# A change to a kernel

A Trainium2 kernel in raw Bass. Each change is traced through the code before it is run; then its result is given, and at the end why.

## The inputs

From the reference program:

~~~python
D_MODEL = 1024
BATCH = 1
SEQ = 512
DEPTH = 1
GRID_W = 64
N_MEM = 256
D_HYENA = 512
HYENA_GROUPS = 8
HYENA_ORDER = 2
SHORT_CONV = 3
FILTER_BANDS = 16
FILTER_EMB = 1 + 2 * FILTER_BANDS
FILTER_FF = 64
DECAY_TARGET = 1e-2
FAST_DECAY_PCT = 0.3
SLOW_DECAY_PCT = 1.5
N_Q_HEADS = 8
N_KV_HEADS = 2
HEAD_DIM = 64
D_ATTN = N_Q_HEADS * HEAD_DIM
D_KV = N_KV_HEADS * HEAD_DIM
Q_BLOCK = 128
ROPE_THETA = 10000.0
D_MIX = D_HYENA + D_ATTN
D_IN = (HYENA_ORDER + 1) * D_HYENA + D_ATTN + 2 * D_KV
MEM_HEADS = 4
MEM_HEAD_DIM = 128
D_MEM_ATTN = MEM_HEADS * MEM_HEAD_DIM
N_GROUPS = 4
EXPERTS_PER_GROUP = 4
N_EXPERTS = N_GROUPS * EXPERTS_PER_GROUP
TOP_K = 2
D_EXPERT = 512
EPS = 1e-6
kernel_name = 'hybrid_hyena_gqa_hmoe_encoder'
~~~

The reference program's inputs, by name, type and shape:

~~~text
x: float32 [1, 512, 1024]
mem: float32 [1, 256, 1024]
norm_mix: float32 [1, 1024]
w_in: float32 [1, 1024, 2304]
hyena_short_w: float32 [1, 3, 1536]
hyena_short_b: float32 [1, 1536]
filt_w1: float32 [1, 33, 64]
filt_b1: float32 [1, 64]
filt_w2: float32 [1, 64, 64]
filt_b2: float32 [1, 64]
filt_w3: float32 [1, 64, 2048]
filt_sin_freq: float32 [1, 2, 64]
hyena_skip: float32 [1, 2, 512]
attn_q_norm: float32 [1, 64]
attn_k_norm: float32 [1, 64]
out_norm_hyena: float32 [1, 512]
out_norm_attn: float32 [1, 512]
w_out: float32 [1, 1024, 1024]
norm_xattn: float32 [1, 1024]
norm_mem: float32 [1, 1024]
w_q_mem: float32 [1, 1024, 512]
w_k_mem: float32 [1, 1024, 512]
w_v_mem: float32 [1, 1024, 512]
mem_q_norm: float32 [1, 128]
mem_k_norm: float32 [1, 128]
w_o_mem: float32 [1, 512, 1024]
norm_moe: float32 [1, 1024]
w_router_grp: float32 [1, 1024, 4]
b_router_grp: float32 [1, 4]
w_router_exp: float32 [1, 1024, 16]
b_router_exp: float32 [1, 16]
w_gate: float32 [1, 16, 1024, 512]
w_up: float32 [1, 16, 1024, 512]
w_down: float32 [1, 16, 512, 1024]
~~~

## The kernel

This version passes the check below. Parts that the changes do not touch are left out, as marked.

~~~python
from contextlib import ExitStack
import numpy as np
import concourse.bass as bass
from concourse import mybir
F32 = mybir.dt.float32
F32R = mybir.dt.float32r
I32 = mybir.dt.int32
ALU = mybir.AluOpType
ACT = mybir.ActivationFunctionType
AX = mybir.AxisListType
P = 128
T, D = 512, 1024
TT, KT = T // P, D // P
NM = 256
MT = NM // P
CH = 512
CT = CH // P
HALF = T // 2
NQ, NKV, HD = 8, 2, 64
MH, MHD = 4, 128
# ... lines 21 to 23 left out
FB, FF = 33, 64
EPS = 1e-6
NB = 28
MAXB = 24
SPARE = 2 * T
# ... lines 29 to 36 left out
COLS = {}
_at = 0
for _name, _n in (("norm_mix", KT), ("norm_xattn", KT), ("norm_mem", KT), ("norm_moe", KT),
                  ("short_w", 3 * 12), ("short_b", 12), ("skip", 2 * CT), ("hyena_norm", CT),
                  ("attn_norm", CT), ("b1", 1), ("b2", 1), ("freq", 2), ("gmq", 1), ("not_first", 1), ("spare", 1), ("token", TT)):
    COLS[_name] = _at
    _at += _n
NCOLS = _at
# ... lines 45 to 51 left out
HR_STEPS = [HR_STEP + 3 * c for c in range(CT)]
def psum_jobs():
    jobs = [("mlp", 0)] + [("memT", j) for j in range(KT // 2)] + [("mlp", 1)]
    def filt(o, tiles):
        return [("filt", o, t, way) for t in tiles for way in range(2)]
    def spec(o, f):
# ... lines 58 to 66 stand in the diff
        jobs += [("inv", o, c) for c in range(CT)]
    jobs += [("mkT", j) for j in range(2)]
    jobs += [("qT", h) for h in range(NQ)] + [("kT", j) for j in range(2 * NKV)] + [("hn",)]
    n = TT * NQ
    jobs += [("S", s) for s in range(AHEAD)]
    for s in range(-2, n):
        if s >= 0 and s % NQ == 0:
            jobs += [("O", s // NQ)]
        if s + 2 + AHEAD < n:
            jobs += [("S", s + 2 + AHEAD)]
        if s + 2 < n:
            jobs += [("PT", s + 2)]
        if s in HR_STEPS:
            jobs += [("hr", HR_STEPS.index(s))]
    jobs += [("yT", k) for k in range(CT)]
    jobs += [("wout", h, i) for h in range(2) for i in range(TT)]
    jobs += [("hT", 1, k) for k in range(KT)]
    jobs += [("mq", i) for i in range(TT)] + [("mqT", h) for h in range(MH)]
    n = TT * 2
    jobs += [("MS", s) for s in range(MAHEAD)]
    for s in range(n):
        if s + MAHEAD < n:
            jobs += [("MS", s + MAHEAD)]
        jobs += [("MPT", s)]
    jobs += [("mo", h) for h in range(MH)]
    jobs += [("wom", h, i) for h in range(2) for i in range(TT)]
    jobs += [("hT", 2, k) for k in range(KT)]
    jobs += [("router",), ("count",), ("records",)]
    return jobs
def build(nc, a, out, xn_dram, y_dram):
    with ExitStack() as ctx:
        base = nc.sbuf_base + (-nc.sbuf_base) % 64
        used = []
        def at(name, kb, shape, dt=F32):
            return nc.alloc_sbuf_tensor_at(name, shape, dt, offset=base + int(kb * KB))
# ... lines 102 to 105 left out
        sum_diff1 = at("sum_diff1", 24, [P, 2, 4, CH])
        qkv = at("qkv", 24, [P, TT, 768])
        rope_tmp = at("rope_tmp", 36, [P, 640])
        mk = at("mk", 40, [P, MT, 512])
        mv = at("mv", 44, [P, MT, 512])
        hT_hi = at("hT_hi", 48, [P, KT, T], F32R)
        hT_lo = at("hT_lo", 64, [P, KT, T], F32R)
# ... lines 113 to 126 stand in the diff
        spec = at("spec", 120, [P, 2, 2, 4, CH])
        decay = at("decay", 152, [P, 4, CH])
        zt = at("zt", 152, [P, 4, CH])
        q_sq = at("q_sq", 152, [P, TT, 512])
# ... lines 131 to 144 stand in the diff
        qT = at("qT", 104, [P, NQ, T], F32R)
        kT = at("kT", 88, [P, NKV, 2, T], F32R)
        v_hi = at("v_hi", 192, [P, TT, NKV * HD], F32R)
        v_lo = at("v_lo", 194, [P, TT, NKV * HD], F32R)
        mkT = at("mkT", 168, [P, MH, NM])
        x2 = at("x2", 120, [P, TT, D])
        yT_hi = at("yT_hi", 136, [P, KT, T], F32R)
        yT_lo = at("yT_lo", 64, [P, KT, T], F32R)
        att = at("att", 152, [P, TT, 512])
        pr = at("pr", 48, [P, NPR, T])
        pT_hi = at("pT_hi", 56, [P, NPR, T], F32R)
        pT_lo = at("pT_lo", 72, [P, NPR, T], F32R)
        att_sq = at("att_sq", 172, [P, 512])
        inv_wide = at("inv_wide", 176, [P, TT, CT, 2, HD])
        o_sq = at("o_sq", 184, [P, TT, 512])
        y_sq = at("y_sq", 176, [P, CT, CH])
        xn = at("xn", 80, [P, TT, D])
        mq = at("mq", 152, [P, TT, 512])
        mqT = at("mqT", 160, [P, MH, T])
        mpT = at("mpT", 176, [P, MH, MT, T])
        moT_hi = at("moT_hi", 104, [P, MH, T], F32R)
        moT_lo = at("moT_lo", 112, [P, MH, T], F32R)
# ... lines 167 to 170 left out
        hgT_hi = at("hgT_hi", 144, [P, KT * P], F32R)
        hgT_lo = at("hgT_lo", 148, [P, KT * P], F32R)
# ... lines 173 to 185 left out
        wr = at("wr", 187, [P, KT, NG + NE])
# ... lines 187 to 189 left out
        cols = at("cols", 196, [P, NCOLS])
# ... lines 191 to 193 left out
        ones = at("ones", 201.5, [P, P])
        blk = at("blk", 202, [P, P])
        tri = at("tri", 202.5, [P, P])
        small = at("small", 203, [P, 400])
        banks = [ctx.enter_context(nc.psum_tensor(f"bank{b}", [P, 512], F32)) for b in range(8)]
        def sem(name):
            return ctx.enter_context(nc.semaphore(name))
        jobs = psum_jobs()
        number, place, uses = {}, {}, [0] * 8
        turn, first_s = 0, jobs.index(("S", 0))
        last_s = max(n for n, j in enumerate(jobs) if j[0] == "PT")
        for n, j in enumerate(jobs):
# ... lines 206 to 215 left out
        def bank(job):
            return banks[place[job][0]]
        def wait_filled(eng, job):
            eng.wait_ge(filled, number[job] + 1)
        def free(ins, job):
            ins.then_inc(freed[place[job][0]], 1)
        def wait_freed(eng, job):
            eng.wait_ge(freed[place[job][0]], place[job][1] + 1)
# ... lines 224 to 227 left out
        ld = {k: sem(f"ld_{k}") for k in ("x", "mem", "cols", "rows", "rope", "ident", "mats", "iota", "w12", "w3", "zemb", "decay",
                                          "dft", "idft", "x2", "g_moe", "wr")}
        ld_back = [sem(f"rows_back{i}") for i in range(TT)]
        ring_ld = [sem(f"ring_ld{s}") for s in range(NSLOT)]
        s_wh = sem("weight_hi_ready")
        s_wl = sem("weight_lo_ready")
        ring_used = sem("ring_used")
        s_hi = sem("hi_ready")
# ... lines 236 to 245 stand in the diff
        s_b = sem("fwd_diff_ready")
        s_pb = sem("prod_b_ready")
        s_ab = sem("prod_used")
        s_z = sem("z_ready")
        s_sq = sem("square_done")
# ... lines 251 to 253 left out
        s_abs = sem("filt_abs_ready")
# ... lines 255 to 308 left out
        def col(name, i=0, n=P):
            c = COLS[name] + i
            return cols[0:n, c:c + 1]
# ... lines 312 to 343 left out
        splits = [("memT", j) for j in range(KT // 2)] + [("hT", 0, k) for k in range(KT)]
        splits += [("yT", k) for k in range(CT)] + [("hT", 1, k) for k in range(KT)] + [("mo", h) for h in range(MH)]
# ... lines 346 to 352 left out
        def _(sp_):
# ... lines 354 to 357 left out
            sp_.dma_start(cols[:], a["cols"]).then_inc(ld["cols"], 16)
            sp_.dma_start(zemb[:], a["zemb"]).then_inc(ld["zemb"], 16)
            sp_.dma_start(w1[:], a["filt_w1"][0]).then_inc(ld["w12"], 16)
            sp_.dma_start(w2[:], a["filt_w2"][0]).then_inc(ld["w12"], 16)
            x_src = a["x"][0].rearrange("(i p) d -> p i d", p=P)
            sp_.dma_start(ident[:], a["mats"][:, 0, :]).then_inc(ld["ident"], 16)
            sp_.dma_start(mem_raw[:], a["mem"][0].rearrange("(j p) d -> p j d", p=P)).then_inc(ld["mem"], 16)
            for n in range(NSLOT):
# ... lines 366 to 372 stand in the diff
            load_piece(NSLOT)
            sp_.dma_start(dft[:], a["dft"]).then_inc(ld["dft"], 16)
            sp_.dma_start(rows[:], a["rows"]).then_inc(ld["rows"], 16)
            sp_.dma_start(rope[:], a["rope"]).then_inc(ld["rope"], 16)
            sp_.dma_start(idft[:], a["idft"]).then_inc(ld["idft"], 16)
            for n in range(NSLOT + 1, len(pieces)):
                load_piece(n)
                if n == last_piece["kv"] + NSLOT:
                    wait_freed(sp_, ("inv", 1, CT - 1))
                    sp_.wait_ge(s_z, 2 * CT)
                    for i in range(TT):
                        sp_.dma_start(x2[:, i, :], x_src[:, i, :]).then_inc(ld["x2"], 16)
# ... lines 385 to 391 left out
            sp_.dma_start(wr[:], a["w_router"]).then_inc(ld["wr"], 16)
            sp_.dma_start(iota[:], a["iota"]).then_inc(ld["iota"], 16)
            sp_.dma_start(g_moe[:], a["g_moe"]).then_inc(ld["g_moe"], 16)
# ... lines 395 to 423 left out
            for i in range(TT):
                for r in range(2):
                    sp_.dma_start(y_back[:, r, i, :], y_dram[r * T + i * P:r * T + (i + 1) * P, :])\
# ... lines 427 to 430 left out
            sp_.wait_ge(s_out, 16 * TT)
        @block.gpsimd
        def _(pool):
            steps = [0]
            def link(ins):
# ... lines 436 to 461 stand in the diff
                    for c in range(4):
                        wait_freed(pool, ("fwd", o, f, c))
                    if n:
                        pool.wait_ge(s_ab, n)
                    pool.tensor_tensor(ab[:, 0, :], ep[:, 0, :], ep[:, 2, :], ALU.add)
                    pool.tensor_tensor(ab[:, 1, :], ep[:, 1, :], ep[:, 3, :], ALU.add).then_inc(s_a, 1)
                    pool.wait_ge(s_a, n + 1)
                    pool.wait_ge(s_b, n + 1)
                    kre, kim = spec[:, o, f, 2, :], spec[:, o, f, 3, :]
                    pool.tensor_tensor(ep[:, 1, :], ab[:, 2, :], kre, ALU.mult)
                    pool.tensor_tensor(ep[:, 3, :], ab[:, 3, :], kim, ALU.mult)
# ... lines 473 to 526 left out
        def _(act):
            steps = [0]
            def link(ins):
                steps[0] += 1
                ins.then_inc(achain, 1)
                act.wait_ge(achain, steps[0])
            def sine(j, dst):
                act.wait_ge(s_arg, j + 1)
                act.activation(dst[:], mlp_arg[:], ACT.Sin).then_inc(s_sin, 1)
            fb_flat = at("junk", 192, [P, D])[:]
            eps = small[:, 395:396]
            def rms(src, first, n, count):
# ... lines 539 to 542 left out
                act.activation(small[:, 16 + first:16 + first + n], small[:, first:first + n], ACT.Sqrt,
                               bias=eps, scale=1.0 / D).then_inc(s_rms, 1)
            act.wait_ge(ld["cols"], 16)
            link(act.activation(eps, col("token"), ACT.Copy, scale=0.0, bias=EPS))
            def abs_pair(o, t):
                wait_freed(act, ("filt", o, t, 0))
# ... lines 549 to 555 stand in the diff
                               scale=1.0 / width).then_inc(s_hrms, 1)
            def weight_hi(lo, n):
                for m in range(lo, lo + n):
                    act.wait_ge(ring_ld[m % NSLOT], 16 * (m // NSLOT + 1))
                    if m >= NSLOT:
                        wait_used(act, m - NSLOT)
                    act.activation(w_hi[m % NSLOT][:], w_raw[m % NSLOT][:], ACT.Copy).then_inc(s_wh, 1)
            def split_hi(job, dst, scale=1.0):
                wait_filled(act, job)
                act.activation(dst, bank(job)[:], ACT.Copy, scale=scale).then_inc(s_hi, 1)
            def centre_tap(lo):
                for c in range(lo, lo + 4):
                    job = ("u", c)
                    wait_filled(act, job)
                    act.activation(u[:, c, :].rearrange("p (two m) -> p two m", two=2),
                                   bank(job)[:].rearrange("p (m two) -> p two m", two=2), ACT.Identity,
                                   bias=col("short_b", c), scale=col("short_w", 12 + c)).then_inc(s_conv, 1)
            def evac(key, n, dst, scale=None):
                for j in range(n):
                    wait_filled(act, (key, j))
                    out_ = dst(j)
                    by = 1.0 if scale is None else small[:, scale + j:scale + j + 1]
                    free(act.activation(out_, bank((key, j))[:, 0:out_.shape[1]], ACT.Copy, scale=by), (key, j))
            def evac_z(o):
                for k in range(4):
                    job = ("zT", o, k)
                    wait_filled(act, job)
                    if o == 0 and k == 0:
                        wait_freed(act, ("filt", 1, 3, 1))
                    if o == 1 and k == 0:
                        wait_filled(act, ("fwd", 0, 1, 3))
                    free(act.activation(zt[:, k, :], bank(job)[:], ACT.Copy), job)
            def evac_fwd(o):
                for f in range(2):
                    for c in range(4):
                        job = ("fwd", o, f, c)
                        wait_filled(act, job)
                        if c == 0:
                            if o == 0 and f == 0:
                                act.wait_ge(s_kab, 4)
                            else:
                                act.wait_ge(s_ab, 2 * o + f)
                        free(act.activation(ep[:, c, :], bank(job)[:], ACT.Copy), job)
            for j in range(KT // 2):
                job = ("memT", j)
                wait_filled(act, job)
                for c in range(2):
                    k = 2 * j + c
                    ins = act.activation(memT_hi[:, k, :], bank(job)[:, c * NM:(c + 1) * NM], ACT.Copy, scale=col("norm_mem", k))
                ins.then_inc(s_hi, 1)
            sine(0, a1)
            weight_hi(0, 3)
            act.wait_ge(ld["x"], 16 * TT)
# ... lines 609 to 615 stand in the diff
            act.wait_ge(s_xn, TT + 1)
            evac("mk", MT, lambda j: mk[:, j, :], 16)
            for k in range(4, KT):
                split_hi(("hT", 0, k), hT_hi[:, k, :], col("norm_mix", k))
            weight_hi(4, 3)
            abs_pair(0, 0)
            abs_pair(0, 1)
            weight_hi(7, 1)
            abs_pair(0, 2)
# ... lines 625 to 637 stand in the diff
            act.wait_ge(ld["rows"], 16)
            act.activation(row("gq"), row("gq"), ACT.Copy, scale=HD ** -0.5).then_inc(s_gq, 1)
            weight_hi(17, 1)
            centre_tap(4)
            weight_hi(18, 1)
# ... lines 643 to 650 left out
            for i in range(TT):
                job = ("q", i)
                wait_filled(act, job)
                if i == 0:
                    wait_filled(act, ("fwd", 1, 1, 3))
                act.activation(q_sq[:, i, :], bank(job)[:], ACT.Square).then_inc(s_qsq, 1)
                free(act.activation(qkv[:, i, 0:512], bank(job)[:], ACT.Copy), job)
# ... lines 658 to 663 left out
            act.activation(v_hi[:], qkv[:, :, 640:768], ACT.Copy).then_inc(s_vhi, 1)
            def q_split_hi(i, roped_count):
                act.wait_ge(s_rope, roped_count)
                act.activation(q_split[:, i, :, 0, :], qkv[:, i, 0:512].rearrange("p (h d) -> p h d", d=HD), ACT.Copy)\
# ... lines 668 to 674 left out
            for w in (0, 2):
                ins = act.activation(k_split[:, :, :, w, :], qkv[:, :, 512:640].rearrange("p i (g d) -> p i g d", d=HD), ACT.Copy)
# ... lines 677 to 679 left out
            for j in range(2):
                wait_filled(act, ("mkT", j))
                free(act.activation(mkT[:, 2 * j:2 * j + 2, :].rearrange("p h m -> p (h m)"), bank(("mkT", j))[:], ACT.Copy),
                     ("mkT", j))
            for c in range(CT):
                act.wait_ge(s_z, CT + c + 1)
                act.activation(y_sq[:, c, :], u[:, c, :], ACT.Square).then_inc(s_ysq, 1)
            for h in range(NQ):
                wait_filled(act, ("qT", h))
                free(act.activation(qT[:, h, :], bank(("qT", h))[:], ACT.Copy), ("qT", h))
            for j in range(2 * NKV):
                wait_filled(act, ("kT", j))
                free(act.activation(kT[:, j // 2, j % 2, :], bank(("kT", j))[:], ACT.Copy), ("kT", j))
            job = ("hn",)
            wait_filled(act, job)
            free(act.activation(small[:, 280:312], bank(job)[:, 0:32], ACT.Sqrt, bias=eps, scale=1.0 / HD), job)
            def gqa_exp(s):
# ... lines 697 to 699 left out
                c0 = 240 + s
                free(act.activation(pr[:, s % NPR, :], bank(("S", s))[:], ACT.Exp, bias=small[:, 100 + s:101 + s],
                                    scale=small[:, c0:c0 + 1],
                                    accum_out=small[:, 140 + s:141 + s]), ("S", s))
            def gqa_pt_hi(s):
# ... lines 705 to 707 left out
                act.activation(pT_hi[:, s % NPR, :], bank(("PT", s))[:], ACT.Copy).then_inc(s_phi, 1)
            def out_square(i):
# ... lines 710 to 712 left out
                free(act.activation(att[:, i, :], bank(job)[:], ACT.Copy), job)
# ... lines 714 to 723 left out
            for k in range(CT):
                split_hi(("yT", k), yT_hi[:, CT + k, :], col("attn_norm", k))
            weight_hi(29, 6)
            def x_norm_squares(first, jobkey, count):
                for i in range(TT):
# ... lines 729 to 733 left out
                    act.activation(small[:, 16 + first + i:17 + first + i], small[:, first + i:first + i + 1], ACT.Sqrt,
                                   bias=eps, scale=1.0 / D).then_inc(s_rms, 1)
# ... lines 736 to 748 left out
            def mem_exp(s):
# ... lines 750 to 753 left out
                for c in range(2):
                    ins = act.activation(pr[:, s % NPR, c * NM:(c + 1) * NM], bank(("MS", s))[:, c * NM:(c + 1) * NM], ACT.Exp,
                                         bias=small[:, 180 + 2 * s + c:181 + 2 * s + c],
                                         scale=small[:, 40 + MH * i + 2 * hp + c:41 + MH * i + 2 * hp + c],
# ... lines 758 to 782 left out
            def hi_part(b, slot_, part, j):
                if not isinstance(b, int) or count(b, j) > NHI:
                    act.wait_ge(s_used, count(b, j) - NHI)
                act.activation(e_hi[buffer(b, j)][:], slot[slot_][:, 1024 * part:1024 * (part + 1)], ACT.Copy).then_inc(s_ehi, 1)
# ... lines 787 to 802 left out
            def actT_hi(b):
                act.wait_ge(s_at, b + 1)
                act.activation(gaT_hi[:], banks[4][:], ACT.Copy).then_inc(s_ahi, 1)
            def out_evac(b, q, used):
                act.wait_ge(s_used, used)
                act.wait_ge(s_meta, b + 1)
                act.activation(eo[q][:, 0:512], banks[5][:], ACT.Copy, scale=meta_g[:, q, :])
                act.activation(eo[q][:, 512:D], banks[6][:], ACT.Copy, scale=meta_g[:, q, :]).then_inc(s_oa, 1)
# ... lines 811 to 841 left out
        def _(dve):
            steps = [0]
            def link(ins):
                steps[0] += 1
                ins.then_inc(dchain, 1)
                dve.wait_ge(dchain, steps[0])
            def range_reduce(j):
                job = ("mlp", j)
                wait_filled(dve, job)
                if j:
                    dve.wait_ge(s_sin, 1)
                link(dve.tensor_scalar(mlp_arg[:], bank(job)[0:FF, :], col("b1" if j == 0 else "b2", 0, FF),
                                       col("freq", j, FF), ALU.add, ALU.mult))
                link(dve.tensor_scalar(mlp_k[:], mlp_arg[:], 1.0 / (2 * np.pi), 12582912.0, ALU.mult, ALU.add))
                link(dve.tensor_scalar(mlp_k[:], mlp_k[:], 12582912.0, None, ALU.subtract))
                hi = 6.28125
                link(dve.scalar_tensor_tensor(mlp_arg[:], mlp_k[:], -hi, mlp_arg[:], ALU.mult, ALU.add))
                link(dve.scalar_tensor_tensor(mlp_arg[:], mlp_k[:], -(2 * np.pi - hi), mlp_arg[:], ALU.mult, ALU.add))
                dve.tensor_scalar(mlp_arg[:], mlp_arg[:], float(np.float32(-3.1415925)), float(np.float32(3.1415925)),
                                  ALU.max, ALU.min).then_inc(s_arg, 1)
            dve.wait_ge(ld["cols"], 16)
            def weight_lo(lo, n):
                for m in range(lo, lo + n):
                    dve.wait_ge(s_wh, m + 1)
                    slot_ = m % NSLOT
                    dve.tensor_tensor(w_lo[slot_][:], w_raw[slot_][:], w_hi[slot_][:].bitcast(F32), ALU.subtract)\
                        .then_inc(s_wl, 1)
            def split_lo(job, dst, hi, scale):
                dve.wait_ge(s_hi, splits.index(job) + 1)
                free(dve.scalar_tensor_tensor(dst, bank(job)[:], scale, hi.bitcast(F32), ALU.mult, ALU.subtract), job)
            range_reduce(0)
            dve.wait_ge(s_arg, 1)
            free(dve.tensor_copy(small[0:1, 399:400], cols[0:1, 0:1]), ("mlp", 0))
            for j in range(KT // 2):
                job = ("memT", j)
                dve.wait_ge(s_hi, splits.index(job) + 1)
                for c in range(2):
                    k = 2 * j + c
                    ins = dve.scalar_tensor_tensor(memT_lo[:, k, :], bank(job)[:, c * NM:(c + 1) * NM], col("norm_mem", k),
                                                   memT_hi[:, k, :].bitcast(F32), ALU.mult, ALU.subtract)
                free(ins, job)
            weight_lo(0, 3)
            range_reduce(1)
            dve.wait_ge(s_rms, 1)
            link(dve.reciprocal(small[:, 20:24], small[:, 20:24]))
# ... lines 887 to 889 left out
            dve.reciprocal(small[:, 16:18], small[:, 16:18]).then_inc(s_xn, 1)
            dve.wait_ge(s_arg, 2)
            free(dve.tensor_copy(small[0:1, 399:400], cols[0:1, 0:1]), ("mlp", 1))
            weight_lo(3, 1)
            for k in range(KT):
                split_lo(("hT", 0, k), hT_lo[:, k, :], hT_hi[:, k, :], col("norm_mix", k))
# ... lines 896 to 940 stand in the diff
                    dve.wait_ge(s_conv, c + 1)
                    pe_, po = bank(job)[:, 0::2], bank(job)[:, 1::2]
                    ue, uo = u[:, c, 0:HALF], u[:, c, HALF:T]
                    w_prev, w_next = col("short_w", c), col("short_w", 24 + c)
                    dve.scalar_tensor_tensor(ue, po, w_next, ue, ALU.mult, ALU.add)
                    link(dve.scalar_tensor_tensor(uo, pe_, w_prev, uo, ALU.mult, ALU.add))
# ... lines 947 to 967 stand in the diff
            filters(1, 3)
# ... lines 969 to 979 stand in the diff
                return dve.tensor_reduce(ss, sq3, AX.X, ALU.add)
            for j in range(MT):
                wait_freed(dve, ("mk", j))
                ins = head_sums(mk[:, j, :].rearrange("p (h d) -> p h d", d=MHD),
                                rope_tmp[:, 0:512].rearrange("p (h d) -> p h d", d=MHD), small[:, 40 + MH * j:44 + MH * j])
                if j < MT - 1:
# ... lines 986 to 991 stand in the diff
                for c in range(4):
                    wait_freed(dve, ("fwd", o, f, c))
                if n == 0:
                    dve.wait_ge(s_kab, 4)
                if o == 1 and f == 0:
                    wait_filled(dve, ("inv", 0, CT - 1))
                dve.tensor_tensor(ab[:, 2, :], ep[:, 0, :], ep[:, 2, :], ALU.subtract)
                dve.tensor_tensor(ab[:, 3, :], ep[:, 1, :], ep[:, 3, :], ALU.subtract).then_inc(s_b, 1)
                dve.wait_ge(s_a, n + 1)
                kre, kim = spec[:, o, f, 0, :], spec[:, o, f, 1, :]
# ... lines 1002 to 1008 left out
                dve.tensor_tensor(ep[:, 0, :], s_[:, 0, :], s_[:, 1, :], ALU.subtract)
                link(dve.tensor_tensor(ep[:, 2, :], s_[:, 2, :], s_[:, 3, :], ALU.add))
                dve.wait_ge(s_pb, n + 1)
                dve.tensor_tensor(ab[:, 0, :], ep[:, 1, :], ep[:, 3, :], ALU.subtract)
                link(dve.tensor_tensor(ab[:, 1, :], tmp[:, 0, :], tmp[:, 1, :], ALU.add))
                dve.tensor_tensor(s_[:, 0, :], ep[:, 0, :], ab[:, 0, :], ALU.add)
                dve.tensor_tensor(s_[:, 2, :], ep[:, 0, :], ab[:, 0, :], ALU.subtract)
                dve.tensor_tensor(s_[:, 1, :], ep[:, 2, :], ab[:, 1, :], ALU.add)
                dve.tensor_tensor(s_[:, 3, :], ep[:, 2, :], ab[:, 1, :], ALU.subtract).then_inc(s_ab, 1)
            def gated(o):
# ... lines 1019 to 1028 stand in the diff
                x3 = qk(i)[:, 0:NQ, :]
                t3 = rope_tmp[:, 0:NQ * HD].rearrange("p (h d) -> p h d", d=HD)
                link(dve.tensor_tensor(x3, x3, row("gq").unsqueeze(1).to_broadcast([P, NQ, HD]), ALU.mult))
                x5 = qkv[:, i, 0:NQ * HD].rearrange("p (h s w d) -> p h s w d", s=2, w=2, d=HD // 4)
                t5 = rope_tmp[:, 0:NQ * HD].rearrange("p (h s w d) -> p h s w d", s=2, w=2, d=HD // 4)
                sn = rope[:, 1, i, :].rearrange("p (s w d) -> p s w d", s=2, w=2)
# ... lines 1035 to 1043 left out
            weight_lo(19, 1)
            pointwise(0, 1)
            weight_lo(20, 2)
            outer_taps(8)
            gated(0)
            weight_lo(22, 1)
            pointwise(1, 0)
            weight_lo(23, 1)
            pointwise(1, 1)
            weight_lo(24, 1)
            dve.wait_ge(ld["rows"], 16)
            dve.wait_ge(ld["rope"], 16)
            dve.wait_ge(s_gq, 1)
            dve.wait_ge(s_hrms, 1)
            link(dve.reciprocal(small[:, 40:48], small[:, 40:48]))
# ... lines 1059 to 1062 left out
            weight_lo(25, 1)
# ... lines 1064 to 1086 left out
            weight_lo(26, 1)
# ... lines 1088 to 1097 left out
            weight_lo(27, 1)
            def q_split_lo(i):
                dve.wait_ge(s_qhi, i + 1)
                dve.tensor_tensor(q_split[:, i, :, 1, :], qkv[:, i, 0:512].rearrange("p (h d) -> p h d", d=HD),
                                  q_split[:, i, :, 0, :].bitcast(F32), ALU.subtract).then_inc(s_qlo, 1)
# ... lines 1103 to 1107 left out
            link(dve.reciprocal(small[:, 230:238], small[:, 230:238]))
# ... lines 1109 to 1112 left out
            dve.tensor_tensor(k_split[:, :, :, 1, :], qkv[:, :, 512:640].rearrange("p i (g d) -> p i g d", d=HD),
                              k_split[:, :, :, 0, :].bitcast(F32), ALU.subtract).then_inc(s_klo, 1)
            q_split_lo(3)
            dve.wait_ge(s_vhi, 1)
            dve.tensor_tensor(v_lo[:], qkv[:, :, 640:768], v_hi[:].bitcast(F32), ALU.subtract).then_inc(s_vlo, 1)
            dve.wait_ge(s_hrms, 3)
            dve.reciprocal(small[:, 240:272], small[:, 240:272]).then_inc(s_qinv, 1)
            gated(1)
            weight_lo(28, 1)
            def hyena_inverse():
                wait_freed(dve, ("hn",))
                dve.reciprocal(small[:, 280:312], small[:, 280:312]).then_inc(s_hrec, 1)
# ... lines 1125 to 1135 left out
            def gqa_max(s):
                wait_filled(dve, ("S", s))
                c0 = 240 + s
                top = small[:, 100 + s:101 + s]
                link(dve.tensor_reduce(top, bank(("S", s))[:], AX.X, ALU.max, negate=True))
                dve.tensor_tensor(top, top, small[:, c0:c0 + 1], ALU.mult).then_inc(s_max, 1)
# ... lines 1142 to 1180 left out
            dve.wait_ge(ld["x2"], 16 * TT)
# ... lines 1182 to 1191 left out
            dve.reciprocal(small[:, 24:28], small[:, 24:28]).then_inc(s_xn, 1)
# ... lines 1193 to 1205 left out
            def mem_max(s):
                wait_filled(dve, ("MS", s))
                c0 = 40 + MH * (s // 2) + 2 * (s % 2)
                top = small[:, 180 + 2 * s:182 + 2 * s]
                link(dve.tensor_reduce(top, bank(("MS", s))[:].rearrange("p (h m) -> p h m", h=2), AX.X, ALU.max, negate=True))
                dve.tensor_tensor(top, top, small[:, c0:c0 + 2], ALU.mult).then_inc(s_max, 1)
# ... lines 1212 to 1242 left out
            dve.reciprocal(small[:, 28:32], small[:, 28:32]).then_inc(s_xn, 1)
            dve.wait_ge(s_xn, TT + 3)
            dve.wait_ge(ld["g_moe"], 16)
# ... lines 1246 to 1258 left out
            dve.tensor_tensor(R3(84, 4), gl, bc(R(80, 4), 4), ALU.subtract).then_inc(s_r1, 1)
# ... lines 1260 to 1280 left out
            dve.tensor_tensor(R(200, 4), R(180, 4), R(176, 4), ALU.subtract).then_inc(s_r3, 1)
# ... lines 1282 to 1301 left out
            for r in range(2):
                at_ = slice(r * TT, (r + 1) * TT)
# ... lines 1304 to 1353 left out
            dve.wait_ge(ld["iota"], 16)
# ... lines 1355 to 1378 left out
            dve.tensor_scalar(rec_sb[:, :, 1], rec_sb[:, :, 1], col("spare"), None, ALU.add).then_inc(s_rec, 1)
            def lo_part(b, slot_, part, j):
                dve.wait_ge(s_ehi, count(b, j))
                at_ = slice(1024 * part, 1024 * (part + 1))
# ... lines 1383 to 1388 left out
            def rows_lo(b):
                dve.wait_ge(s_rhi, b + 1)
                for half in range(2):
                    at_ = slice(512 * half, 512 * (half + 1))
# ... lines 1393 to 1400 left out
            def actT_lo(b):
                dve.wait_ge(s_ahi, b + 1)
                dve.tensor_tensor(gaT_lo[:], banks[4][:], gaT_hi[:].bitcast(F32), ALU.subtract).then_inc(s_alo, 1)
# ... lines 1404 to 1433 left out
        def _(pe):
            def done(ins):
                ins.then_inc(filled, 1)
# ... lines 1437 to 1440 left out
            def transposes(job, srcs, width=P):
# ... lines 1442 to 1444 left out
                done(ins)
            def mlp(j):
                job = ("mlp", j)
                open_bank(pe, job)
                if j == 0:
                    pe.wait_ge(ld["w12"], 32)
                    pe.wait_ge(ld["zemb"], 16)
                    done(pe.matmul(bank(job)[0:FF, :], w1[:], zemb[:], start=True, stop=True))
                else:
                    pe.wait_ge(s_sin, 1)
                    done(pe.matmul(bank(job)[0:FF, :], w2[:], a1[:], start=True, stop=True))
            def hT_jobs(n, src, ready):
                for k in range(KT):
                    ready(k)
                    transposes(("hT", n, k), [src[:, i, k * P:(k + 1) * P] for i in range(TT)])
            def residual_done(key):
                def ready(k):
                    if k % (KT // 2) == 0:
                        for i in range(TT):
                            wait_freed(pe, (key, 2 * k // KT, i))
                return ready
            def chunk_jobs(name, act_hi, act_lo, weights_first=False, width=512, part=slice(None), split=None):
                for n in range(first_piece[name], last_piece[name] + 1)[part]:
# ... lines 1468 to 1470 left out
                    for j, job in enumerate(jobs_):
                        if k0 == 0:
                            open_bank(pe, job)
                        tile_ = slice(j * P, (j + 1) * P)
                        for kk in range(nk):
# ... lines 1476 to 1486 left out
                            if final:
                                done(ins)
                    if not final:
                        ins.then_inc(ring_used, 1)
            def filter_jobs(o, tiles):
                for t in tiles:
# ... lines 1493 to 1513 stand in the diff
            def z_jobs(o):
                for k in range(4):
                    if k == 0:
                        if o == 0:
                            for c in range(CT):
                                wait_freed(pe, ("u", c))
                        else:
                            pe.wait_ge(s_z, CT)
                    transposes(("zT", o, k), [u[:, c, k * P:(k + 1) * P] for c in range(CT)])
            mlp(0)
            pe.wait_ge(ld["ident"], 16)
            pe.wait_ge(ld["mem"], 16)
            for j in range(KT // 2):
                transposes(("memT", j), [mem_raw[:, m, k * P:(k + 1) * P] for k in (2 * j, 2 * j + 1) for m in range(MT)])
            mlp(1)
# ... lines 1529 to 1538 stand in the diff
            spec_jobs(0, 1)
            filter_jobs(1, (2, 3))
# ... lines 1541 to 1551 stand in the diff
                        job = ("fwd", o, f, c)
                        open_bank(pe, job)
                        if f == 0 and c == 0:
                            for k in range(4):
                                wait_freed(pe, ("zT", o, k))
                        par = c // 2
                        done(accumulate(job, bank(job)[:], [(dft[:, k, c, f * P:(f + 1) * P], zt[:, 2 * par + k, :])
                                                            for k in range(2)]))
            def inv_jobs(o):
                pe.wait_ge(s_ab, 2 * o + 2)
                if o == 0:
                    pe.wait_ge(ld["idft"], 16)
                for c in range(CT):
# ... lines 1565 to 1570 left out
                    done(ins)
# ... lines 1572 to 1590 left out
            pe.wait_ge(s_ysq, CT)
            for t in range(TT):
                for c in range(CT):
                    at_ = 2 * (CT * t + c)
                    ins = pe.matmul(bank(job)[:, at_:at_ + 2], y_sq[:, c, t * P:(t + 1) * P], blk[:, 0::HD], start=True, stop=True)
            done(ins)
# ... lines 1597 to 1600 left out
            def score(s):
# ... lines 1602 to 1609 left out
                done(accumulate(job, bank(job)[:], [(qT[:, h, i * P:(i + 1) * P], kT[:, h // 4, part, :]) for part in range(2)]))
# ... lines 1611 to 1613 left out
            def pv(s):
# ... lines 1615 to 1623 left out
                for k in range(4):
                    tile_ = slice(k * P, (k + 1) * P)
# ... lines 1626 to 1640 left out
            pe.wait_ge(s_yh, CT)
            chunk_jobs("wo0", yT_hi, yT_lo, part=slice(0, 2))
            pe.wait_ge(s_att, TT)
            for k in range(CT):
# ... lines 1645 to 1689 left out
            pe.wait_ge(ld["wr"], 16)
# ... lines 1691 to 1768 left out
def _constants():
# ... lines 1770 to 1794 left out
    decay = np.exp((-tl[:, None] * deltas[None, :]).astype(f32).astype(np.float64))[parity].reshape(4, P, CH).transpose(1, 0, 2)
    inv = 10000.0 ** (-np.arange(16) / 16.0)
    rope = np.zeros((P, 2, TT, HD))
    for i in range(TT):
        tok = i * P + np.arange(P)
        for s, pos in enumerate((tok // 64, tok % 64)):
            a = pos[:, None] * inv[None, :]
            for wv in range(2):
                c0 = 32 * s + 16 * wv
# ... lines 1804 to 1815 left out
def kernel(**inputs):
# ... lines 1817 to 1826 left out
    not_first = np.ones((P, 1), np.float32)
    not_first[0] = 0.0
# ... lines 1829 to 1851 left out
~~~

## The check

Each version is built for the chip and then run in the instruction-level simulator with its race detector on. The run must end, and the outputs must be finite and agree with the reference within bounds. A version can fail by a data race, a semaphore race, a deadlock, NaN or inf, wrong values, a read of memory that it has not written, or a refusal by the build. The simulator fills memory that was never written with NaN and refuses most reads of bytes that still belong to an earlier tile.

## Change 1, to the kernel above

~~~diff
--- before.py
+++ after.py
@@ -58,9 +58,9 @@
         return [("spec", o, f, c) for c in range(4)]
     jobs += [("mk", j) for j in range(MT)] + [("hT", 0, k) for k in range(KT)] + filt(0, range(4))
     jobs += [("mv", j) for j in range(MT)]
-    jobs += [("l1", 0)] + spec(0, 0) + filt(1, (0, 1)) + spec(0, 1) + filt(1, (2, 3))
-    jobs += [("u", c) for c in range(4)] + [("l1", 1)] + spec(1, 0) + spec(1, 1)
-    jobs += [("zT", 0, k) for k in range(4)] + [("u", c) for c in range(4, 8)]
+    jobs += spec(0, 0) + filt(1, (0, 1)) + spec(0, 1) + filt(1, (2, 3))
+    jobs += [("u", c) for c in range(4)] + [("l1", 0)] + spec(1, 0) + spec(1, 1)
+    jobs += [("zT", 0, k) for k in range(4)] + [("u", c) for c in range(4, 8)] + [("l1", 1)]
     for o in range(2):
         jobs += ([("zT", o, k) for k in range(4)] if o else []) + [("fwd", o, f, c) for f in range(2) for c in range(4)]
         jobs += [("u", c) for c in range(8, 12)] if o == 0 else [(key, i) for key in ("q", "kv") for i in range(TT)]
@@ -113,14 +113,14 @@
         hT = at("hT", 48, [P, KT, T])
         memT_hi = at("memT_hi", 80, [P, KT, NM], F32R)
         memT_lo = at("memT_lo", 88, [P, KT, NM], F32R)
-        w3 = at("w3", 96, [FF, 2048])
+        w3 = [at("w3_sum", 96, [P, 2, CH]), at("w3_diff", 100, [P, 2, CH])]
         x_in = at("x_in", 120, [P, TT, D])
         mem_raw = at("mem_raw", 136, [P, MT, D])
         w1 = at("w1", 144, [FB, FF])
         w2 = at("w2", 144.5, [FF, FF])
         zemb = at("zemb", 146, [FB, T])
         a1 = at("a1", 148, [FF, T])
-        a2 = at("a2", 150, [FF, T])
+        a2 = at("a2", 150, [P, T])
         u = at("u", 80, [P, 12, T])
         dft = at("dft", 104, [P, 2, 4, HALF])
         idft = at("idft", 112, [P, 2, 4, HALF])
@@ -131,14 +131,12 @@
         ep = at("ep", 160, [P, 4, CH])
         mlp_arg = at("mlp_arg", 172, [FF, T])
         mlp_k = at("mlp_k", 174, [FF, T])
-        l1sum = at("l1sum", 168, [P, CH])
-        rnorm = at("rnorm", 170, [P, CH])
+        l1sum = [at("l1sum0", 168, [P, CH]), at("l1sum1", 170, [P, CH])]
         fabs = [at("fabs0", 172, [P, 2, CH]), at("fabs1", 140, [P, 2, CH])]
         ab = at("ab", 168, [P, 4, CH])
         sum_diff0 = at("sum_diff0", 176, [P, 2, 4, CH])
         sum_diff = [sum_diff0, sum_diff1]
         sd = at("sd", 176, [P, 2, 4, CH])
-        fb = [at("fb0", 192, [P, 2, CH]), at("fb1", 136, [P, 2, CH])]
         tmp = at("tmp", 192, [P, 2, CH])
         q_split = at("q_split", 136, [P, TT, NQ, 2, HD], F32R)
         k_split = at("k_split", 160, [P, TT, NKV, 3, HD], F32R)
@@ -236,10 +234,9 @@
         s_xn = sem("xn_ready")
         s_arg = sem("mlp_arg_ready")
         s_sin = sem("mlp_sin_done")
-        s_spdm = sem("spdm_ready")
         s_l1 = sem("l1_added")
-        s_rn = sem("rnorm_ready")
-        s_ke = sem("spec_parts_ready")
+        s_skip = sem("skip_scaled")
+        s_w3 = sem("filter_weights_ready")
         s_kab = sem("spec_ready")
         s_conv = sem("conv_ready")
         s_a = sem("fwd_sum_ready")
@@ -366,7 +363,10 @@
                 load_piece(n)
             for i in range(TT):
                 sp_.dma_start(x_in[:, i, :], x_src[:, i, :]).then_inc(ld["x"], 16)
-            sp_.dma_start(w3[:], a["filt_w3"][0]).then_inc(ld["w3"], 16)
+            w3_src = a["filt_w3"][0].rearrange("f (o w n) -> f o w n", o=2, w=2)
+            for part_, way in ((0, 0), (1, 1)):
+                sp_.dma_start(w3[0][FF * part_:FF * (part_ + 1), :, :], w3_src[:, :, way, :]).then_inc(ld["w3"], 16)
+            sp_.dma_start(w3[1][0:FF, :, :], w3_src[:, :, 0, :]).then_inc(ld["w3"], 16)
             sp_.dma_start(decay[:], a["decay"]).then_inc(ld["decay"], 16)
             for n, m in ((1, ones), (2, blk), (3, tri)):
                 sp_.dma_start(m[:], a["mats"][:, n, :]).then_inc(ld["mats"], 16)
@@ -436,26 +436,17 @@
                 steps[0] += 1
                 ins.then_inc(pchain, 1)
                 pool.wait_ge(pchain, steps[0])
-            def filter_parts(o, t):
-                wait_freed(pool, ("filt", o, t, 0))
-                wait_freed(pool, ("filt", o, t, 1))
-                fwd, bwd = fb[t % 2][:, 0, :], fb[t % 2][:, 1, :]
-                pool.tensor_tensor(sum_diff[o][:, 0, t, :], fwd, bwd, ALU.add)
-                pool.tensor_tensor(sum_diff[o][:, 1, t, :], fwd, bwd, ALU.subtract).then_inc(s_spdm, 1)
             def spec_parts(o, f):
-                pool.wait_ge(s_ke, 2 * o + f + 1)
+                for c in range(4):
+                    wait_freed(pool, ("spec", o, f, c))
                 for c in range(2):
                     pool.tensor_tensor(spec[:, o, f, c, :], ep[:, c, :], ep[:, 2 + c, :], ALU.add)
                     last = pool.tensor_tensor(spec[:, o, f, 2 + c, :], ep[:, c, :], ep[:, 2 + c, :], ALU.subtract)
                 last.then_inc(s_kab, 1)
-            for t in range(4):
-                filter_parts(0, t)
-            for f in range(2):
-                spec_parts(0, f)
-                filter_parts(1, 2 * f)
-                filter_parts(1, 2 * f + 1)
-            for f in range(2):
-                spec_parts(1, f)
+            pool.memset(a2[FF:P, 0:1], 0.0).then_inc(s_w3, 1)
+            for o in range(2):
+                for f in range(2):
+                    spec_parts(o, f)
             for o in range(2):
                 for f in range(2):
                     n = 2 * o + f
@@ -549,7 +540,14 @@
                 wait_freed(act, ("filt", o, t, 1))
                 if 4 * o + t >= 2:
                     act.wait_ge(s_l1, 4 * o + t - 1)
-                act.activation(fabs[t % 2][:], fb[t % 2][:], ACT.Abs).then_inc(s_abs, 1)
+                act.activation(fabs[t % 2][:], sum_diff[o][:, :, t, :], ACT.Abs).then_inc(s_abs, 1)
+            def evac_spec(o, f):
+                if 2 * o + f:
+                    act.wait_ge(s_kab, 2 * o + f)
+                for c in range(4):
+                    job = ("spec", o, f, c)
+                    wait_filled(act, job)
+                    free(act.activation(ep[:, c, :], bank(job)[:], ACT.Copy), job)
             def head_rms(first, n, width, count, floor=None):
                 act.wait_ge(s_ms, count)
                 act.activation(small[:, first:first + n], small[:, first:first + n], ACT.Sqrt, bias=eps if floor is None else floor,
@@ -609,7 +607,11 @@
             rms(x_in, 4, TT, TT)
             act.wait_ge(ld["mem"], 16)
             rms(mem_raw, 0, MT, TT + MT)
-            sine(1, a2)
+            act.wait_ge(s_arg, 2)
+            act.activation(a2[0:FF, :], mlp_arg[:], ACT.Sin)
+            act.activation(a2[FF:P, 1:T], mlp_arg[:, 1:T], ACT.Sin).then_inc(s_sin, 1)
+            act.wait_ge(ld["w3"], 48)
+            act.activation(w3[1][FF:P, :, :], w3[0][FF:P, :, :], ACT.Copy, scale=-1.0).then_inc(s_w3, 1)
             weight_hi(3, 1)
             for k in range(4):
                 split_hi(("hT", 0, k), hT_hi[:, k, :], col("norm_mix", k))
@@ -625,13 +627,17 @@
             abs_pair(0, 3)
             evac("mv", MT, lambda j: mv[:, j, :], 16)
             weight_hi(8, 3)
+            evac_spec(0, 0)
             abs_pair(1, 0)
             abs_pair(1, 1)
+            evac_spec(0, 1)
             abs_pair(1, 2)
             weight_hi(11, 1)
             abs_pair(1, 3)
             weight_hi(12, 2)
             centre_tap(0)
+            evac_spec(1, 0)
+            evac_spec(1, 1)
             weight_hi(14, 1)
             evac_z(0)
             weight_hi(15, 2)
@@ -896,45 +902,29 @@
             weight_lo(4, 3)
             dve.wait_ge(ld["decay"], 16)
             def filters(o, t):
-                fwd, bwd = ("filt", o, t, 0), ("filt", o, t, 1)
-                if 4 * o + t >= 2:
-                    dve.wait_ge(s_spdm, 4 * o + t - 1)
-                    dve.wait_ge(s_abs, 4 * o + t - 1)
-                if o == 0 and t == 1:
-                    dve.wait_ge(s_hi, KT // 2)
-                wait_filled(dve, fwd)
-                free(dve.tensor_tensor(fb[t % 2][:, 0, :], bank(fwd)[:], decay[:, t, :], ALU.mult), fwd)
-                wait_filled(dve, bwd)
-                mask = col("not_first") if t == 0 else 1.0
-                free(dve.scalar_tensor_tensor(fb[t % 2][:, 1, :], bank(bwd)[:], mask, decay[:, t, :], ALU.mult, ALU.mult), bwd)
+                for part_ in range(2):
+                    job = ("filt", o, t, part_)
+                    wait_filled(dve, job)
+                    free(dve.tensor_tensor(sum_diff[o][:, part_, t, :], bank(job)[:], decay[:, t, :], ALU.mult), job)
             def l1_add(o, t):
                 dve.wait_ge(s_abs, 4 * o + t + 1)
-                fwd, bwd = fabs[t % 2][:, 0, :], fabs[t % 2][:, 1, :]
+                plus, minus = fabs[t % 2][:, 0, :], fabs[t % 2][:, 1, :]
                 if t == 0:
-                    if o == 1:
-                        wait_filled(dve, ("l1", 0))
-                    dve.tensor_tensor(l1sum[:], fwd, bwd, ALU.add).then_inc(s_l1, 1)
+                    dve.tensor_tensor(l1sum[o][:], plus, minus, ALU.max).then_inc(s_l1, 1)
                 else:
-                    link(dve.tensor_tensor(l1sum[:], l1sum[:], fwd, ALU.add))
-                    dve.tensor_tensor(l1sum[:], l1sum[:], bwd, ALU.add).then_inc(s_l1, 1)
+                    link(dve.tensor_tensor(plus, plus, minus, ALU.max))
+                    dve.tensor_tensor(l1sum[o][:], l1sum[o][:], plus, ALU.add).then_inc(s_l1, 1)
                 dve.wait_ge(s_l1, 4 * o + t + 1)
             def l1_norm(o):
-                wait_filled(dve, ("l1", o))
-                if o == 1:
-                    dve.wait_ge(s_ke, 2)
-                free(dve.tensor_scalar(rnorm[:], bank(("l1", o))[:], EPS, None, ALU.add), ("l1", o))
-                wait_freed(dve, ("l1", o))
-                dve.reciprocal(rnorm[:], rnorm[:]).then_inc(s_rn, 1)
-                dve.wait_ge(s_rn, o + 1)
-            def normed_spec(o, f):
-                if 2 * o + f:
-                    dve.wait_ge(s_kab, 2 * o + f)
-                for c in range(4):
-                    job = ("spec", o, f, c)
-                    wait_filled(dve, job)
-                    free(dve.tensor_tensor(ep[:, c, :], bank(job)[:], rnorm[:], ALU.mult), job)
-                wait_freed(dve, ("spec", o, f, 3))
-                dve.tensor_copy(small[0:1, 398:399], cols[0:1, 0:1]).then_inc(s_ke, 1)
+                job = ("l1", o)
+                wait_filled(dve, job)
+                at_ = slice(60 + CT * o, 60 + CT * (o + 1))
+                free(dve.tensor_scalar(small[:, at_], bank(job)[:, 0:2 * CT:2], EPS, None, ALU.add), job)
+                wait_freed(dve, job)
+                c0 = COLS["skip"] + CT * o
+                dve.tensor_tensor(small[:, 72 + CT * o:72 + CT * (o + 1)], small[:, at_], cols[:, c0:c0 + CT], ALU.mult)\
+                    .then_inc(s_skip, 1)
+                link(dve.reciprocal(small[:, at_], small[:, at_]))
             def outer_taps(lo):
                 for c in range(lo, lo + 4):
                     job = ("u", c)
@@ -947,21 +937,17 @@
                     dve.scalar_tensor_tensor(ue[:, 1:HALF], po[:, 0:HALF - 1], w_prev, ue[:, 1:HALF], ALU.mult, ALU.add)
                     free(dve.scalar_tensor_tensor(uo[:, 0:HALF - 1], pe_[:, 1:HALF], w_next, uo[:, 0:HALF - 1],
                                                   ALU.mult, ALU.add), job)
-            filters(0, 0)
-            filters(0, 1)
             for t in range(4):
-                l1_add(0, t)
-                if t < 2:
-                    filters(0, t + 2)
-                if t == 1:
-                    weight_lo(7, 1)
-            l1_norm(0)
+                filters(0, t)
+            weight_lo(7, 1)
+            l1_add(0, 0)
+            l1_add(0, 1)
             weight_lo(8, 3)
-            normed_spec(0, 0)
+            l1_add(0, 2)
+            l1_add(0, 3)
             filters(1, 0)
             filters(1, 1)
             l1_add(1, 0)
-            normed_spec(0, 1)
             filters(1, 2)
             l1_add(1, 1)
             weight_lo(11, 1)
@@ -969,11 +955,9 @@
             l1_add(1, 2)
             l1_add(1, 3)
             weight_lo(12, 2)
-            l1_norm(1)
             outer_taps(0)
+            l1_norm(0)
             weight_lo(14, 1)
-            normed_spec(1, 0)
-            normed_spec(1, 1)
             weight_lo(15, 3)
             def head_sums(x3, sq3, ss):
                 link(dve.tensor_tensor(sq3, x3, x3, ALU.mult))
@@ -986,6 +970,7 @@
                     link(ins)
             ins.then_inc(s_ms, 1)
             outer_taps(4)
+            l1_norm(1)
             weight_lo(18, 1)
             def pointwise(o, f):
                 n = 2 * o + f
@@ -1019,10 +1004,12 @@
                 for c in range(CT):
                     job = ("inv", o, c)
                     wait_filled(dve, job)
-                    free(dve.scalar_tensor_tensor(u[:, c, :], u[:, c, :], col("skip", o * CT + c), bank(job)[:],
+                    n = CT * o + c
+                    free(dve.scalar_tensor_tensor(u[:, c, :], u[:, c, :], small[:, 72 + n:73 + n], bank(job)[:],
                                                   ALU.mult, ALU.add), job)
                     wait_freed(dve, job)
-                    dve.tensor_tensor(u[:, c, :], u[:, c, :], u[:, CT * (o + 1) + c, :], ALU.mult).then_inc(s_z, 1)
+                    dve.scalar_tensor_tensor(u[:, c, :], u[:, c, :], small[:, 60 + n:61 + n], u[:, CT * (o + 1) + c, :],
+                                             ALU.mult, ALU.mult).then_inc(s_z, 1)
             def qk(i):
                 return qkv[:, i, 0:640].rearrange("p (h d) -> p h d", d=HD)
             def roped(i, keys_done):
@@ -1493,21 +1480,24 @@
                     for way in range(2):
                         job = ("filt", o, t, way)
                         open_bank(pe, job)
-                        c0 = (2 * o + way) * CH
-                        done(pe.matmul(bank(job)[:], a2[:, t * P:(t + 1) * P], w3[:, c0:c0 + CH], start=True, stop=True))
+                        done(pe.matmul(bank(job)[:], a2[:, t * P:(t + 1) * P], w3[way][:, o, :], start=True, stop=True))
             def l1_job(o):
                 job = ("l1", o)
                 open_bank(pe, job)
                 if o == 0:
                     pe.wait_ge(ld["mats"], 48)
                 pe.wait_ge(s_l1, 4 * o + 4)
-                done(pe.matmul(bank(job)[:], ones[:], l1sum[:], start=True, stop=True))
+                for c in range(CT):
+                    ins = pe.matmul(bank(job)[:, 2 * c:2 * c + 2], l1sum[o][:, c * P:(c + 1) * P], ones[:, 0:2], start=True, stop=True)
+                done(ins)
             def spec_jobs(o, f):
                 for c in range(4):
                     job = ("spec", o, f, c)
                     open_bank(pe, job)
                     if c == 0:
-                        pe.wait_ge(s_spdm, 4 * o + 4)
+                        for t in range(4):
+                            for part_ in range(2):
+                                wait_freed(pe, ("filt", o, t, part_))
                     par = c // 2
                     done(accumulate(job, bank(job)[:], [(dft[:, k, c, f * P:(f + 1) * P], sum_diff[o][:, c % 2, 2 * par + k, :])
                                                         for k in range(2)]))
@@ -1529,10 +1519,9 @@
             chunk_jobs("mk", memT_hi, memT_lo, split=lambda k: ("memT", k // 2))
             hT_jobs(0, x_in, lambda k: pe.wait_ge(s_xn, TT))
             pe.wait_ge(s_sin, 2)
-            pe.wait_ge(ld["w3"], 16)
+            pe.wait_ge(s_w3, 2)
             filter_jobs(0, range(4))
             chunk_jobs("mv", memT_hi, memT_lo)
-            l1_job(0)
             pe.wait_ge(ld["dft"], 16)
             spec_jobs(0, 0)
             filter_jobs(1, (0, 1))
@@ -1541,11 +1530,12 @@
             for k in range(KT):
                 wait_freed(pe, ("hT", 0, k))
             chunk_jobs("v", hT_hi, hT_lo, weights_first=True)
-            l1_job(1)
+            l1_job(0)
             spec_jobs(1, 0)
             spec_jobs(1, 1)
             z_jobs(0)
             chunk_jobs("g1", hT_hi, hT_lo, weights_first=True)
+            l1_job(1)
             def fwd_jobs(o):
                 for f in range(2):
                     for c in range(4):
~~~

### Trace

1. Hunks, in order.
   - Job list: both l1 jobs move later, ("l1",0) after u0-3 and ("l1",1) after u4-7.
   - Buffers: w3 becomes two [P,2,CH] tiles (96, 100). a2 grows to P partitions. l1sum becomes two tiles (168, 170). rnorm and fb go.
   - Semaphores: s_spdm, s_rn and s_ke go; s_skip and s_w3 come.
   - SP: three w3 loads, 48 in all.
   - Pool: filter_parts goes, a memset of `a2[FF:P, 0:1]` comes, and spec_parts waits on spec banks freed.
   - ACT: Abs reads sum_diff; evac_spec is new; a2 is written in two halves; a negated w3 half is made.
   - DVE: filters writes sum_diff directly, l1 uses max, and l1_norm writes small 60..67 and 72..79. normed_spec goes, and gated takes scalars from small.
   - PE: K=128 filter matmuls, l1 as four N=2 matmuls, moved l1_job calls.

2. Algebra. The way-0 matmul gives h·Wf + h_b·Wb, and way 1 gives the difference through `scale=-1.0`. The masked backward token is index 0 of the lower half, zeroed by the memset; ACT fills `1:T`. This matches the old mask, which acted at t=0 on partition 0. |f|+|b| = max(|f+b|,|f-b|), so l1 is unchanged. The division moves to the end: (inv + u·skip·L)·(1/L)·gate, with L = l1+EPS. The channel sits on the partition in u, and `l1sum[o][:, c*P:(c+1)*P]` as stationary puts channel c·128+p on partition p; columns 0,2,4,6 are read. Values agree.

3. Who writes w3 and a2 before the first read? DMAs fill w3[0][0:64], w3[0][64:128] and w3[1][0:64]. ACT waits `ld["w3"], 48` and writes w3[1][64:128]. PE waits `s_w3, 2`: one increment from Pool's memset, one from ACT, so neither alone satisfies it. `s_sin, 2` covers both a2 sines: the increment is on the later one, and the Trainium skill calls the ScalarE queue strict FIFO. Every byte is written. The column split `(o w n)` equals the old (2o+way)·CH. The a2 bytes 150-152 on partitions 64-127 meet only spec(1,1), written after filt(1) is read.

4. Banks. Lines 206 to 215 are left out, so the placement is not printed; the name `turn` suggests round robin over 8. On that reading: filt(0) 0-7, mv 0,1, spec00 2-5, filt1(0,1) 6,7,0,1, spec01 2-5, filt1(2,3) 6,7,0,1, u0-3 2-5, l1_0 6, spec10 7,0,1,2, spec11 3-6, zT 7,0,1,2, u4-7 3-6, l1_1 7. PE's calls follow this order: v, l1_job(0), spec 1,0, spec 1,1, z, g1, l1_job(1).

5. Deadlock? DVE runs filters(0,0..3), weight_lo(7), l1_add(0,0), (0,1). ACT's weight_hi(7) comes after abs(0,0), (0,1), which need freed filt banks. abs(0,2) needs s_l1≥1 and abs(0,3) needs 2; both are met before DVE's weight_lo(8,3) blocks. evac mv needs lo piece 7 at most by the apparent order. Then evac_spec(0,0) frees 2-5. abs(1,0) needs s_l1≥3, abs(1,1) 4, abs(1,2) 5, abs(1,3) 6; l1_add(1,0) and (1,1) come before each blocking weight_lo. l1_norm(0) follows outer_taps(0), and its PE job follows u0-3. spec11's last bank (6) is freed by l1_norm(0), before weight_lo(14), which waits for ACT's weight_hi(14) after evac_spec(1,1). No cycle.

6. Removed wait: DVE no longer waits on spec(1,1) before head_sums writes rope_tmp (36-38), which overlies sum_diff1[:,1,2,:], read by PE in spec(1,f,3). Does anything order it? DVE's `weight_lo(14, 1)` waits s_wh≥15, given by ACT's weight_hi(14) after evac_spec(1,1), which waited filled for c=3. Ordered.

7. Removed wait: l1_job(1), with s_l1≥8, stood before spec(1,0). Pool's spec_parts(1,0) writes 136-144 over fabs1 at 140-144, which DVE's l1_add(1,3) reads. Now l1_job(0) waits only 4. However, spec(1,0,3) opens bank 2, last used by u0, freed in outer_taps(0) after l1_add(1,3) on DVE, which ends with `dve.wait_ge(s_l1, 4 * o + t + 1)`. Pool waits for all four c freed. This closes on the round-robin placement only.

8. Other overlaps. l1sum[0] and l1sum[1] lie under ab[0], ab[1]: Pool writes them after fwd(0,0) is freed, and PE's fwd follows l1_job(1). fabs0 under ab[2], ab[3] is used by DVE itself, and ACT's last write was awaited through s_abs. ep: evac_spec waits s_kab, evac_fwd waits 4. Writing fabs1 over mem_raw follows ACT's waits on filled memT. spec(0,0) over x_in follows the hT transposes. sum_diff reads by PE wait for all eight filt banks freed. decay under zt: evac_z waits freed filt(1,3,1).

9. l1_norm's adjacent DVE instructions: the add is freed, then awaited by wait_freed before `dve.tensor_tensor(small[:, 72...` reads it. The reciprocal then overwrites the operand in place without a wait. Is that write after read a hazard? The Trainium skill warns of same-engine read-after-write and calls the VectorE queue strict FIFO; a later instruction's write trails the earlier stream's reads of four columns. Nobody waits on s_skip, but link(reciprocal) awaits a later DVE instruction, as the passing pointwise does for ep[:,0]. gated thus reads finished scalars. A detector strict about write-after-read remains a small risk.

10. small 60..67 and 72..79: printed users cover 4-55, 100-195, 230-311 and 395-399. Left-out lines may use others; none is seen to collide.

11. Legality: ACT from partitions 0-63 to 64-127 starts on a quadrant boundary. Matmul output [P,2] and ones[:,0:2] resemble the hn matmul. Four `start=True` groups in one bank use disjoint columns and do not accumulate, so clearing bits is harmless. Pool's memset touches SBUF only.

12. Weighing: no certain fault was found. The riskiest new access is Pool's spec_parts(1,0) over fabs1, closed by outer_taps(0) freeing u0's bank before spec(1,0,3) under round robin. The residual risks are that placement, the in-place reciprocal, and unseen columns of small. The forecast is a pass.

Verdict before the run: it passes the check (chance of passing: 77 in 100).

### Result

The version passed the check. It also gave the right result on a Trainium2 chip.

## Why change 1 passed

A near version deadlocked:

~~~text
DeadlockException: Deadlock detected!
simulate(): machine quiescent with 49 timeline(s) still parked — deadlock:
  core 0 I-2027: parked on SemWait { wait: SyncWait { sync_type: semaphore, id: 100, ant_name: Some("psum_filled"), wait_mode: sem_ge_imm, wait_value: Some(31), wait_reg: None }, receive_overhead_ns: 7 }
  core 0 I-211: parked on SemWait { wait: SyncWait { sync_type: semaphore, id: 135, ant_name: Some("ring_used"), wait_mode: sem_ge_imm, wait_value: Some(7), wait_reg: None }, receive_overhead_ns: 0 }
[cut]
~~~

From that version to this one:

~~~diff
--- before.py
+++ after.py
@@ -235,5 +235,4 @@
         s_arg = sem("mlp_arg_ready")
         s_sin = sem("mlp_sin_done")
-        s_spdm = sem("spdm_ready")
         s_l1 = sem("l1_added")
         s_skip = sem("skip_scaled")
@@ -1497,5 +1496,7 @@
                     open_bank(pe, job)
                     if c == 0:
-                        pe.wait_ge(s_spdm, 4 * o + 4)
+                        for t in range(4):
+                            for part_ in range(2):
+                                wait_freed(pe, ("filt", o, t, part_))
                     par = c // 2
                     done(accumulate(job, bank(job)[:], [(dft[:, k, c, f * P:(f + 1) * P], sum_diff[o][:, c % 2, 2 * par + k, :])
~~~

The easiest break was the filter-to-spectrum handoff. The change removes Pool's `filter_parts`, which held the only printed increment of `s_spdm` (`.then_inc(s_spdm, 1)`). PE's `spec_jobs` formerly waited `s_spdm, 4 * o + 4`. The passing version waits for what now writes `sum_diff`: `wait_freed(pe, ("filt", o, t, part_))` over four tiles and two parts. DVE's `filters` gives these increments on the instructions that write the tile, so the eight waits mean that the data has landed.

The near version differs only in declaring `s_spdm` and still waiting on it, with no increment left. PE stops at `spec(0,0)` with the wait at 4. The printed message is consistent: the jobs before `spec(0,0)` number 1+4+1+2+8+8+2 = 26, the four spec jobs take 26 to 29, and `filt(1,0,0)` is job 30, so `psum_filled` at 31 is likely DVE's `filters(1, 0)`, starved behind PE. The `ring_used` wait at 7 is likely a downstream waiter; its code is left out, and the printed part of the message does not show PE's own entry.

The rule comes from the code: a wait whose every increment has been removed never ends. The simulator pass and the chip result are separate runs; both passed.

The trace in hindsight. The forecast was right. Step 8 closed the deciding handoff: "sum_diff reads by PE wait for all eight filt banks freed"; step 5's deadlock search did not test it, and step 12 ranked another access first.

Step 3 is false in "meet only spec(1,1)": `q_split` and `yT_hi` (both 136 to 152) and `hgT_lo` (148 to 152) also cover 150 to 152, later.

Step 10 is false in "printed users cover 4-55": `rms(mem_raw, 0, MT, TT + MT)` uses columns 0 and 1 too.

Steps 4 and 7 rested on the left-out bank placement, and step 5's "by the apparent order" and step 10's unseen columns on left-out lines. The pass shows no fault from these or from step 9's in-place reciprocal, without proving the placement.

To carry over. When a change deletes the block that increments a semaphore, search every engine for waits on it, leave none, and move each that guards a read of bytes that now have a new writer to an event given by that writer, as PE's `s_spdm` wait became waits on the freed filter banks.
